# A change to a kernel

A Trainium2 kernel in Tile. Each change is traced through the code before it is run; then its result is given, and at the end why.

## The inputs

From the reference program:

~~~python
D_MODEL = 1024
BATCH = 1
SEQ = 512
DEPTH = 1
SSM_HEADS = 16
SSM_HEAD_DIM = 64
SSM_WIDTH = SSM_HEADS * SSM_HEAD_DIM
SSM_GROUPS = 2
SSM_STATE = 128
SSM_CONV = 4
SSM_CHUNK = 256
SSM_CONV_WIDTH = SSM_WIDTH + 2 * SSM_GROUPS * SSM_STATE
MLA_HEADS = 8
MLA_Q_RANK = 384
MLA_KV_RANK = 256
MLA_NOPE_DIM = 128
MLA_ROPE_DIM = 64
MLA_V_DIM = 128
MLA_WIDTH = MLA_HEADS * MLA_V_DIM
MIX_WIDTH = SSM_WIDTH + MLA_WIDTH
ATTN_BLOCK = 128
ROPE_THETA = 10000.0
IN_SPLITS = (SSM_WIDTH, SSM_CONV_WIDTH, SSM_HEADS, MLA_Q_RANK, MLA_KV_RANK, MLA_ROPE_DIM)
IN_WIDTH = sum(IN_SPLITS)
PEER_HEADS = 8
PEER_N_KEYS = 128
PEER_N_EXPERTS = PEER_N_KEYS ** 2
PEER_HALF_DIM = 128
PEER_TOPK = 16
PEER_TOKEN_BLOCK = 128
DEEPNORM_ALPHA = (2.0 * DEPTH) ** 0.25
DEEPNORM_BETA = (8.0 * DEPTH) ** -0.25
NORM_EPS = 1e-5
kernel_name = 'hybrid_ssd_mla_peer_block'
~~~

The reference program's inputs, by name, type and shape:

~~~text
x: float32 [1, 512, 1024]
ln_in_g: float32 [1024]
ln_in_b: float32 [1024]
w_in: float32 [1, 1024, 3280]
conv_w: float32 [1, 4, 1536]
conv_b: float32 [1, 1536]
dt_bias: float32 [1, 16]
a_log: float32 [1, 16]
d_skip: float32 [1, 16]
ssm_norm_g: float32 [1, 1024]
q_norm_g: float32 [1, 384]
w_q_b: float32 [1, 384, 1536]
kv_norm_g: float32 [1, 256]
w_kv_b: float32 [1, 256, 2048]
w_out: float32 [1, 2048, 1024]
ln_mix_g: float32 [1, 1024]
ln_mix_b: float32 [1, 1024]
w_query: float32 [1, 1024, 2048]
sub_keys: float32 [1, 8, 2, 128, 128]
u_table: float32 [1, 16384, 1024]
v_table: float32 [1, 16384, 1024]
ln_ffn_g: float32 [1, 1024]
ln_ffn_b: float32 [1, 1024]
~~~

## The kernel

This version passes the check below. Parts that the changes do not touch are left out, as marked.

~~~python
import math
from contextlib import ExitStack
import numpy as np
import concourse.bass as bass
import concourse.tile as tile
from concourse import mybir
from concourse._compat import with_exitstack
F32 = mybir.dt.float32
F32R = mybir.dt.float32r
F16 = mybir.dt.float16
BF16 = mybir.dt.bfloat16
I32 = mybir.dt.int32
U32 = mybir.dt.uint32
AF = mybir.ActivationFunctionType
OP = mybir.AluOpType
AX = mybir.AxisListType
PSUM = bass.MemoryType.PSUM
DRAM = bass.MemoryType.DRAM
S = 512
D = 1024
NB = 4
EPS = 1e-5
ALPHA = 2.0 ** 0.25
NEG = -1.0e30
SCALE = 192.0 ** -0.5
NT = 384
LEAD = 29
GSC = 2.0 ** 14
C_TRI, C_PQ, C_DK, C_RK = [i * 128 for i in range(4)]
C_COS = 512
C_SIN = C_COS + 512
C_END = C_SIN + 512
S_NT, S_NU, S_IO, S_IA, S_END = 0, 128, 256, 384, 640
P_CW, P_CB, P_LG, P_LB, P_QG, P_KG, P_SG, P_END = 0, 48, 60, 68, 76, 79, 81, 89
DBG = {}
@with_exitstack
def tile_block(ctx: ExitStack, tc: tile.TileContext, I, out):
    nc = tc.nc
    ctx.enter_context(tc.manual_schedule())
    V, A, T, G = nc.vector, nc.scalar, nc.tensor, nc.gpsimd
    opened = []
    def dump(name, ap):
        if name in DBG:
            nc.sync.dma_start(DBG[name], ap)
    def pool(name, bufs=1, **kw):
        p = tc.alloc_tile_pool(name=name, bufs=bufs, **kw)
        opened.append(p)
        return p
    def close(*ps):
        for p in ps:
            opened.remove(p)
            p.release()
    def mm3(ps, lh, ll, rh, rl, start, stop):
        T.matmul(ps, lh, rh, start=start, stop=False)
        T.matmul(ps, lh, rl, start=False, stop=False)
        T.matmul(ps, ll, rh, start=False, stop=stop)
    class Stream:
        def __init__(self, p, name, srcs, shape, raw=2, la=1, lo=None):
            self.lo = lo or (lambda n: V)
            self.p, self.name, self.srcs, self.shape, self.rawb, self.la = p, name, srcs, shape, raw, la
            self.raw, self.w, self.nl, self.ns = {}, {}, 0, 0
        def loads(self, m):
            while self.nl < min(m, len(self.srcs)):
                t = self.p.tile(self.shape, F32, name=self.name + "r", bufs=self.rawb)[:, :self.srcs[self.nl].shape[-1]]
                nc.sync.dma_start(t, self.srcs[self.nl])
                self.raw[self.nl] = t
                self.nl += 1
        def splits(self, m):
            while self.ns < min(m, len(self.srcs)):
# ... lines 70 to 73 left out
                h = self.p.tile(self.shape, F32R, name=self.name + "h", bufs=self.la + 1)[:, :w]
                l = self.p.tile(self.shape, F32R, name=self.name + "l", bufs=self.la + 1)[:, :w]
# ... lines 76 to 80 left out
        def get(self, n):
            self.w.pop(n - 1, None)
            self.splits(n + 1 + self.la)
            return self.w[n]
    def rsqrt(p, v, shape, tag):
        a = p.tile(shape, F32, name=tag + "a", bufs=2)
        b = p.tile(shape, F32, name=tag + "b", bufs=2)
        y = p.tile(shape, F32, name=tag + "y", bufs=2)
        V.tensor_scalar(a.bitcast(U32), v.bitcast(U32), 1, None, op0=OP.logical_shift_right)
        V.tensor_scalar(y.bitcast(U32), a.bitcast(U32), -1.0, float(0x5F3759DF), op0=OP.mult, op1=OP.add)
        for _ in range(3):
            V.scalar_tensor_tensor(a, y, -0.5, y, op0=OP.mult, op1=OP.mult)
            V.tensor_tensor(b, a, v, op=OP.mult)
            V.scalar_tensor_tensor(y, b, 1.5, y, op0=OP.add, op1=OP.mult)
        return y
    def norm_stats(p, t, tag):
        st = p.tile([128, 2, 6], F32, name=tag + "st", bufs=2)
        mv = p.tile([128, 2], F32, name=tag + "mv", bufs=2)
        ve = p.tile([128, 1], F32, name=tag + "ve", bufs=2)
        for i in range(2):
            V.bn_stats(st[:, i], t[:, i * 512:(i + 1) * 512])
        V.bn_aggr(mv, st.rearrange("p a b -> p (a b)"))
        V.tensor_scalar(ve, mv[:, 1:2], EPS, None, op0=OP.add)
        return mv, rsqrt(p, ve, [128, 1], tag)
    cst = pool("cst")
    cs2 = pool("cs2", side="right")
    C = cs2.tile([128, C_END], F32, name="C")
    PAR = cs2.tile([128, P_END], F32, name="PAR")
    HR = cs2.tile([128, 48], F32, name="HR")
    ident = cst.tile([128, 128], F32, name="ident")
    iotaE = cst.tile([128, 128, 8], F16, name="iotaE")
    iaE = cst.tile([128, 16, 16], F16, name="iaE")
# ... lines 113 to 115 left out
    idb = cs2.tile([128, 128], BF16, name="idb")
    nt4 = cs2.tile([128, 4, 128], BF16, name="nt4")
    nub = cs2.tile([128, 128], BF16, name="nub")
    ones = cs2.tile([128, 128], F32, name="ones")
    def rows(t, i):
        nc.sync.dma_start(t, bass.AP(tensor=I["rows"].tensor, offset=I["rows"].offset + i * D,
                                       ap=[[0, 128], [D, 2], [1, D]]))
    dram = pool("dram", space=DRAM)
    xsp = dram.tile([NB, 128, D], F32, name="xsp")
    gsp = dram.tile([NT // 64, 128, 128, 64], F32, name="gsp")
    wst = pool("wst")
    hp = pool("hp")
    HH = hp.tile([128, 8, S], F32R, name="HH")
    HL = hp.tile([128, 8, S], F32R, name="HL")
    xres = pool("xres")
    XH = xres.tile([128, NB, D], F32, name="XH")
    lat = pool("lat", side="right")
# ... lines 133 to 136 left out
    pa = lambda: psA.tile([128, 512], F32, name="pa")
    pb = lambda: psB.tile([128, 512], F32, name="pb")
    zt = ssd.tile([128, NB, D], F32, name="zt")
    lnp = pool("lnp")
    items, lo_eng = [], []
    def plan(srcs, eng=None):
        items.extend(srcs)
        lo_eng.extend([eng or V] * len(srcs))
    wo_ = [I["wo"][k] for k in range(16)]
    wqn_ = [I["wqn"][k * 128:(k + 1) * 128, e * 1024:(e + 1) * 1024] for e in range(2) for k in range(8)]
    ut_ = [I["ut"][i] for i in range(128)]
    plan([I["wf"][i] for i in range(13)] + [I["wz"][i] for i in range(8)] + [I["wf"][i] for i in range(13, 18)])
    plan([I["wqkv"][p][:, o:o + n] for p in range(4) for o, n in ((0, 896), (896, 640), (1536, 640))])
    plan(wo_)
    plan(wo_[:4])
    plan(wqn_, G)
    plan(wo_[4:], G)
    plan(wo_)
    plan([I["wqr"][m] for m in range(16)], G)
    plan(ut_[:LEAD], G)
    plan(wqn_, G)
    plan(ut_[LEAD:])
    win = Stream(wst, "wi", items, [128, 1024], raw=2, lo=lambda n: lo_eng[n])
    cnt = [0]
    def item():
        cnt[0] += 1
        return win.get(cnt[0] - 1)
    for b in range(NB):
        nc.sync.dma_start(XH[:, b], I["x"][b * 128:(b + 1) * 128, :])
# ... lines 166 to 169 left out
    C0 = lnp.tile([128, S_END], F32, name="C0")
# ... lines 171 to 175 left out
    mv4 = lnp.tile([128, NB, 2], F32, name="mv4")
    ve4 = lnp.tile([128, NB], F32, name="ve4")
    for b in range(NB):
        st6 = lnp.tile([128, 2, 6], F32, name="st6", bufs=2)
# ... lines 180 to 184 left out
    nm4 = lnp.tile([128, NB], F32, name="nm4")
# ... lines 186 to 192 left out
    for k in range(8):
        ps = pa() if k % 2 else pb()
        for b in range(NB):
            T.transpose(ps[:, b * 128:(b + 1) * 128], XH[:, b, k * 128:(k + 1) * 128], ident)
        ht = lnp.tile([128, S], F32, name="ht", bufs=2)
        A.activation(ht, ps, AF.Identity, bias=PAR[:, P_LB + k:P_LB + k + 1], scale=PAR[:, P_LG + k:P_LG + k + 1])
# ... lines 199 to 205 left out
    for b in range(NB):
        G.tensor_tensor(XH[:, b], XH[:, b], zt[:, 0], op=OP.mult)
        G.tensor_tensor(XH[:, b], XH[:, b], zt[:, 1], op=OP.add)
        G.dma_start(xsp[b], XH[:, b])
    close(lnp)
    xs = ssd.tile([128, NB, D], F32, name="xs")
    btok = ssd.tile([128, NB, 2, 128], F32, name="btok")
    bcT = ssd.tile([128, 4, S], F32, name="bcT")
    kd = lat.tile([128, S], F32, name="kd")
    qlh = lat.tile([128, 3, S], F32R, name="qlh")
    qll = lat.tile([128, 3, S], F32R, name="qll")
    kvh = lat.tile([128, 2, S], F32R, name="kvh")
    kvl = lat.tile([128, 2, S], F32R, name="kvl")
    kpe = [lat.tile([128, S], F32R, name=f"kpe{i}") for i in range(4)]
    wk = pool("wk")
    def proj(i):
        h, l = item()
        h = h.rearrange("p (k c) -> p k c", k=8)
        l = l.rearrange("p (k c) -> p k c", k=8)
        ps = pa()
        for k in range(8):
            mm3(ps, h[:, k], l[:, k], HH[:, k], HL[:, k], k == 0, k == 7)
        return ps
    cu, co = {}, {}
    def conv_a(i, ps):
        c = i - 1
        u = wk.tile([128, S + 3], F32, name="cu", bufs=2)
        a = wk.tile([128, S], F32, name="ca", bufs=3)
        V.memset(u[:, 0:3], 0.0)
        A.activation(u[:, 3:], ps, AF.Copy)
        w = lambda t: PAR[:, P_CW + c * 4 + t:P_CW + c * 4 + t + 1]
        V.tensor_scalar(a, u[:, 0:S], w(0), PAR[:, P_CB + c:P_CB + c + 1], op0=OP.mult, op1=OP.add)
        for t in range(1, 4):
            V.scalar_tensor_tensor(a, u[:, t:t + S], w(t), a, op0=OP.mult, op1=OP.add)
        cu[i] = a
    def conv_b(i):
        a = cu.pop(i)
        if i <= 4:
            o = bcT[:, i - 1]
        else:
            o = wk.tile([128, S], F32, name="co", bufs=2)
        A.activation(o, a, AF.Silu)
        co[i] = o
    def conv_c(i):
        o = co.pop(i)
        if i in (3, 4):
            return
        ps = pb()
        for c in range(NB):
            T.transpose(ps[:, c * 128:(c + 1) * 128], o[:, c * 128:(c + 1) * 128], ident)
        pv = ps.rearrange("p (c t) -> p c t", c=NB)
        if i <= 2:
            A.activation(btok[:, :, i - 1, :], pv, AF.Copy)
        else:
            A.activation(xs[:, :, (i - 5) * 128:(i - 4) * 128], pv, AF.Copy)
    dtt = ssw.tile([128, NB, 16], F32, name="dtt")
    nac = ssw.tile([128, NB, 16], F32, name="nac")
    eac = ssw.tile([128, NB, 16], F32, name="eac")
    dec_s = ssw.tile([128, NB, 16], F32, name="decs")
    cdec = ssw.tile([128, NB, 16], F32, name="cdec")
    aa = ssw.tile([128, NB, 16], F32, name="aa")
    ssq = ssw.tile([128, NB], F32, name="ssq")
    def dt_prep():
        ps = pb()
        for c in range(NB):
            T.transpose(ps[:, c * 16:(c + 1) * 16], kd[64:80, c * 128:(c + 1) * 128], ident[64:80, 64:80])
        t = [ssw.tile([128, NB, 16], F32, name=f"dp{i}") for i in range(5)]
        nA = ssw.tile([128, 16], F32, name="nA")
# ... lines 274 to 280 left out
        V.tensor_scalar(d, e, 2.0, None, op0=OP.add)
        V.reciprocal(r, d)
        V.tensor_tensor(e, e, r, op=OP.mult)
        V.tensor_tensor(d, e, e, op=OP.mult)
# ... lines 285 to 288 left out
        V.scalar_tensor_tensor(r, r, 2.0, e, op0=OP.mult, op1=OP.mult)
        V.scalar_tensor_tensor(dtt, x, 0.0, r, op0=OP.max, op1=OP.add)
# ... lines 291 to 293 left out
        ps = pb()
# ... lines 295 to 300 left out
        A.activation(f(eac), f(nac), AF.Exp, scale=-1.0)
# ... lines 302 to 308 left out
    def ssd_a(c, g):
        sl = slice(c * 128, (c + 1) * 128)
        if g == 0:
# ... lines 312 to 314 left out
            cbT = SD["cb"] = ssw.tile([128, 2, 128], F32, name="cbT")
            A.activation(cbT.rearrange("p a b -> p (a b)"), pc[:, :256], AF.Copy)
            SD["de"] = ssw.tile([128, 16, 128], F32, name="de")
# ... lines 318 to 330 left out
    def ssd_x(c):
        xdt = SD["xdt"] = ssw.tile([128, D], F32, name="xdt")
        V.tensor_tensor(hb(xdt), hb(xs[:, c]), dtt[:, c, :, None].to_broadcast([128, 16, 64]), op=OP.mult)
        if c < NB - 1:
            xdw = SD["xdw"] = ssw.tile([128, D], F32, name="xdw")
            V.tensor_tensor(hb(xdw), hb(xdt), dec_s[:, c, :, None].to_broadcast([128, 16, 64]), op=OP.mult)
        V.tensor_tensor(hb(xs[:, c]), hb(xs[:, c]), HR[:, 32:48, None].to_broadcast([128, 16, 64]), op=OP.mult)
    def ssd_off(c):
        y = xs[:, c]
        if c:
            for g in range(2):
                po = pb()
                T.matmul(po, bcT[:, 2 + g, c * 128:(c + 1) * 128], prev[0][:, g * 512:(g + 1) * 512],
                         start=True, stop=True)
                yo = ssw.tile([128, 512], F32, name="yo", bufs=2)
                V.tensor_tensor(hb(yo), hb(po), eac[:, c, g * 8:(g + 1) * 8, None].to_broadcast([128, 8, 64]), op=OP.mult)
                V.tensor_tensor(y[:, g * 512:(g + 1) * 512], y[:, g * 512:(g + 1) * 512], yo, op=OP.add)
    def ssd_y(c, g):
        y = xs[:, c]
        for q in (2 * g, 2 * g + 1):
            pd = pb()
            for h in range(4):
                hh = q * 4 + h
                T.matmul(pd[:, h * 128:(h + 1) * 128], SD["de"][:, hh],
                         SD["xdt"][:, (hh // 2) * 128:(hh // 2 + 1) * 128], start=True, stop=True)
            pv = bass.AP(tensor=pd.tensor, offset=pd.offset, ap=[pd.ap[0], [256, 2], [192, 2], [1, 64]])
            yv = y[:, q * 256:(q + 1) * 256].rearrange("p (a b q) -> p a b q", a=2, b=2)
            V.tensor_tensor(yv, yv, pv, op=OP.add)
    def ssd_s(c):
        nxt = ssw.tile([128, D], F32, name="prev", bufs=2)
        if c:
            V.tensor_tensor(hb(nxt), hb(prev[0]), cdec[:, c, :, None].to_broadcast([128, 16, 64]), op=OP.mult)
        for g in range(2):
            pS = pb()
            T.matmul(pS, btok[:, c, g], SD["xdw"][:, g * 512:(g + 1) * 512], start=True, stop=True)
            if c:
                V.tensor_tensor(nxt[:, g * 512:(g + 1) * 512], nxt[:, g * 512:(g + 1) * 512], pS, op=OP.add)
            else:
                A.activation(nxt[:, g * 512:(g + 1) * 512], pS, AF.Copy)
        prev[0] = nxt
    def gate(c):
        y = xs[:, c]
        V.tensor_tensor(y, y, zt[:, c], op=OP.mult)
        sc = ssw.tile([128, D], F32, name="xdw")
        A.activation(sc, y, AF.Square, accum_out=ssq[:, c:c + 1])
    def gate2(cs):
        n = len(cs)
        v = ssw.tile([128, n], F32, name=f"gv{n}", bufs=2)
        V.tensor_scalar(v, ssq[:, cs[0]:cs[0] + n], 1.0 / 1024, EPS, op0=OP.mult, op1=OP.add)
        rs = rsqrt(ssw, v, [128, n], f"rq{n}")
        for i, c in enumerate(cs):
            if i % 2:
                A.activation(xs[:, c], xs[:, c], AF.Copy, scale=rs[:, i:i + 1])
            else:
                V.tensor_scalar(xs[:, c], xs[:, c], rs[:, i:i + 1], None, op0=OP.mult)
    def rope(pool_, px, prot, tag):
        a = pool_.tile([128, S], F32, name=tag, bufs=2)
        b = pool_.tile([128, S], F32, name=tag, bufs=2)
        V.tensor_tensor(a, px, cosT, op=OP.mult)
        V.tensor_tensor(b, prot, sinT, op=OP.mult)
        V.tensor_tensor(a, a, b, op=OP.add)
        return a
    def k_rope():
        p1, p2 = pb(), pb()
        T.matmul(p1, C[0:64, C_DK:C_DK + 128], kd[0:64], start=True, stop=True)
        T.matmul(p2, C[0:64, C_RK:C_RK + 128], kd[0:64], start=True, stop=True)
        kr = rope(wk, p1, p2, "co")
        for e in range(2):
            a, z = slice(e * 64, e * 64 + 64), slice(64 - e * 64, 128 - e * 64)
            h, l = kpe[2 * e], kpe[2 * e + 1]
            V.memset(h[z].bitcast(F32), 0.0)
            V.memset(l[z].bitcast(F32), 0.0)
            A.activation(h[a], kr[a], AF.Copy)
            V.tensor_tensor(l[a], kr[a], h[a], op=OP.subtract)
    dp = dt_prep()
    for i in range(13):
        ps = proj(i)
# ... lines 408 to 431 left out
    def do(n):
        for f, *a in work[n]:
            f(*a)
# ... lines 435 to 454 left out
    def lat_sum(i):
        if i in (13, 16):
            pss[0] = pa()
        T.matmul(pss[0], ones, sqs.pop(i), start=i in (13, 16), stop=i in (15, 17))
    def lat_norm(i):
        n = 384 if i == 15 else 256
        r = wk2.tile([128, S], F32, name="rr")
        ve = wk2.tile([128, S], F32, name="sq", bufs=3)
        t2 = wk2.tile([128, S], F32, name="sq", bufs=3)
# ... lines 464 to 467 left out
        V.tensor_tensor(t2, t2, ve, op=OP.mult)
        V.scalar_tensor_tensor(r, t2, 1.5, r, op0=OP.add, op1=OP.mult)
        lo, hi, g0, oh, ol = (0, 3, P_QG, qlh, qll) if i == 15 else (3, 5, P_KG, kvh, kvl)
# ... lines 471 to 475 left out
    for i in range(13, 18):
        ps = proj(i)
        q = qraw[i - 13] = wk2.tile([128, S], F32, name=f"qr{i - 13}")
        A.activation(q, ps, AF.Copy)
        sqs[i] = wk2.tile([128, S], F32, name="sq", bufs=3)
# ... lines 481 to 490 left out
    mix = pool("mix")
    MH = mix.tile([128, 16, S], F32R, name="MH")
    ML = mix.tile([128, 16, S], F32R, name="ML")
    for k in range(8):
        ps = pa()
# ... lines 496 to 509 left out
    pp = lambda: psP.tile([128, 512], F32, name="pp")
    pt3 = [[ml.tile([128, 256], F32R, name=f"pt3{i}{j}") for j in range(2)] for i in range(2)]
# ... lines 512 to 515 left out
    def evac(ps, h, l):
        A.activation(h, ps, AF.Copy)
        V.tensor_tensor(l, ps, h, op=OP.subtract)
    def pair(nm, w=S, bufs=2):
        return (ml.tile([128, w], F32R, name=nm + "h", bufs=bufs), ml.tile([128, w], F32R, name=nm + "l", bufs=bufs))
    def mla_proj(h):
        p = h // 2
        if h % 2 == 0:
# ... lines 524 to 528 left out
            qx = ml.tile([128, S], F32, name="qx")
# ... lines 530 to 532 left out
            vh = ml.tile([128, NB, 256], F32R, name="vh", bufs=2)
            vl = ml.tile([128, NB, 256], F32R, name="vl", bufs=2)
# ... lines 535 to 554 left out
        ps = pp()
# ... lines 556 to 561 left out
        ps = pp()
# ... lines 563 to 568 left out
    def scores(h, qb):
# ... lines 570 to 572 left out
        ps = psS.tile([128, 512], F32, name="psc")
# ... lines 574 to 578 left out
        mx = ml.tile([128, 1], F32, name="mx", bufs=4)
        sm = ml.tile([128, 1], F32, name="sm", bufs=4)
        V.tensor_reduce(mx, ps[:, :n], axis=AX.X, op=OP.max)
        V.tensor_scalar(mx, mx, -SCALE, None, op0=OP.mult)
        P = ml.tile([128, S], F32, name="P", bufs=8)
# ... lines 584 to 587 left out
    TT = {}
    def p_tr(h, kb):
        ps = psT.tile([128, 512], F32, name="pt")
# ... lines 591 to 601 left out
    def p_v(h, kb):
        vh, vl = vv[h // 2]
        hs = slice((h % 2) * 128, (h % 2) * 128 + 128)
        if kb == 0:
            MO[h] = psO.tile([128, 512], F32, name="po")
        th, tl, q0 = TT.pop((h, kb))
        mm3(MO[h][:, q0:], vh[:, kb, hs], vl[:, kb, hs], th, tl, kb == 0, kb == 3)
        if kb == 3:
            evac(MO.pop(h), MH[:, 8 + h], ML[:, 8 + h])
    for _ in mla_proj(0):
# ... lines 612 to 622 left out
        for _ in g:
# ... lines 624 to 638 left out
    px = lambda: psX.tile([128, 512], F32, name="px")
    pw = lambda: psW.tile([128, 512], F32, name="pw")
    pu = lambda: psU.tile([128, 512], F32, name="pu")
    xt = pool("xt", side="right")
    XTH = xt.tile([128, 8, NT], F32R, name="XTH")
    XTL = xt.tile([128, 8, NT], F32R, name="XTL")
    rt = pool("rt", side="right")
    X3H = rt.tile([128, 8, 128], F32R, name="X3H")
    X3L = rt.tile([128, 8, 128], F32R, name="X3L")
    lnq = pool("lnq")
    ROW = lnq.tile([128, 2, D], F32, name="ROW")
    rows(ROW, 2)
    hres = {}
    def load_h(b):
        hres[b] = lnq.tile([128, D], F32, name="hres", bufs=2)
        nc.sync.dma_start(hres[b], xsp[b])
    def w_out_step(acc, bl, k):
        h, l = item()
        for b in bl:
            bs = slice(b * 128, (b + 1) * 128)
            for e in range(2):
                cs = slice(e * 512, (e + 1) * 512)
                mm3(acc[b, e], MH[:, k, bs], ML[:, k, bs], h[:, cs], l[:, cs], k == 0, k == 15)
    def ln_mix(b, acc):
        t = lnq.tile([128, D], F32, name="xm", bufs=2)
        for e in range(2):
            cs = slice(e * 512, (e + 1) * 512)
            V.scalar_tensor_tensor(t[:, cs], hres[b][:, cs], ALPHA, acc[b, e], op0=OP.mult, op1=OP.add)
        mv, rs = norm_stats(lnq, t, "lm")
        V.scalar_tensor_tensor(t, t, mv[:, 0:1], ROW[:, 0], op0=OP.subtract, op1=OP.mult)
        V.scalar_tensor_tensor(t, t, rs, ROW[:, 1], op0=OP.mult, op1=OP.add)
        nc.sync.dma_start(xsp[b], t)
        return t
    def xt_block(b, t):
        bs = slice(b * 128, (b + 1) * 128)
        for e in range(2):
            ps = px()
            for k in range(4):
                T.transpose(ps[:, k * 128:(k + 1) * 128], t[:, (e * 4 + k) * 128:(e * 4 + k + 1) * 128], ident)
            pv_ = ps.rearrange("p (k c) -> p k c", k=4)
            oh, ol = (X3H[:, e * 4:e * 4 + 4], X3L[:, e * 4:e * 4 + 4]) if b == 3 else \
                (XTH[:, e * 4:e * 4 + 4, bs], XTL[:, e * 4:e * 4 + 4, bs])
            A.activation(oh, pv_, AF.Copy)
            V.tensor_tensor(ol, pv_, oh, op=OP.subtract)
    SK = rt.tile([128, 16, 128], F32, name="SK")
    nc.sync.dma_start(SK.rearrange("p a b -> p (a b)"), I["skT"])
    sc, scb, qT = {}, {}, {}
    def w_query_fm(m):
        if m < 16:
            h, l = item()
            h = h.rearrange("p (k c) -> p k c", k=8)
            l = l.rearrange("p (k c) -> p k c", k=8)
            ps = pw()
            for k in range(8):
                mm3(ps[:, :256], h[:, k], l[:, k], XTH[:, k, 128:384], XTL[:, k, 128:384], k == 0, k == 7)
            qT[m] = rt.tile([128, 256], F32, name="qT", bufs=2)
            A.activation(qT[m], ps[:, :256], AF.Copy)
        if m > 0:
            m -= 1
            q = qT.pop(m)
            for e in range(2):
                b = 1 + e
                if m == 0:
                    sc[b] = rt.tile([128, 16, 128], F32, name="sc", bufs=2)
                if m % 4 == 0:
                    scb[b] = px()
                T.matmul(scb[b][:, (m % 4) * 128:(m % 4 + 1) * 128], q[:, e * 128:(e + 1) * 128], SK[:, m],
                         start=True, stop=True)
                if m % 4 == 3:
                    A.activation(sc[b][:, m - 3:m + 1].rearrange("p a b -> p (a b)"), scb[b], AF.Copy)
    def w_query_tm(b, pool_q):
        xh = (lambda k: (X3H[:, k], X3L[:, k])) if b == 3 else \
            (lambda k: (XTH[:, k, b * 128:(b + 1) * 128], XTL[:, k, b * 128:(b + 1) * 128]))
        sc[b] = rt.tile([128, 16, 128], F32, name="sc", bufs=2)
        pend = []
        def finish(hf, q):
            for e in range(2):
                ps = px()
                for k in range(4):
                    T.transpose(ps[:, k * 128:(k + 1) * 128], q[:, (e * 4 + k) * 128:(e * 4 + k + 1) * 128], ident)
                qt = rt.tile([128, 512], F32, name="qt", bufs=2)
                A.activation(qt, ps, AF.Copy)
                yield 0
                ps = px()
                m0 = hf * 8 + e * 4
                for k in range(4):
                    T.matmul(ps[:, k * 128:(k + 1) * 128], qt[:, k * 128:(k + 1) * 128], SK[:, m0 + k],
                             start=True, stop=True)
                A.activation(sc[b][:, m0:m0 + 4].rearrange("p a b -> p (a b)"), ps, AF.Copy)
                yield 0
        tail = iter(())
        for hf in range(2):
            acc = [pool_q(), pool_q()]
            for k in range(8):
                h, l = item()
                xh_, xl_ = xh(k)
                for e in range(2):
                    cs = slice(e * 512, (e + 1) * 512)
                    mm3(acc[e], xh_, xl_, h[:, cs], l[:, cs], k == 0, k == 7)
                if k % 2:
                    next(tail, None)
                yield 1.3
            q = rt.tile([128, D], F32, name="eq")
            for e in range(2):
                A.activation(q[:, e * 512:(e + 1) * 512], acc[e], AF.Copy)
            tail = finish(hf, q)
        for _ in tail:
            yield 0.3
    TV, TI, TS, PO = {}, {}, {}, {}
    def top16(src, w, val, idx, n):
        for g0 in range(0, n, 4):
            gs = range(g0, min(n, g0 + 4))
            t2 = {}
            for g in gs:
                V.max(val[:, g, 0:8], src(g))
            for g in gs:
                V.max_index(idx[:, g, 0:8], val[:, g, 0:8], src(g))
            for g in gs:
                t2[g] = rt.tile([128, 128], F32, name="t2", bufs=4)[:, :w]
                V.match_replace(t2[g], val[:, g, 0:8], src(g), NEG)
            for g in gs:
                V.max(val[:, g, 8:16], t2[g])
            for g in gs:
                V.max_index(idx[:, g, 8:16], val[:, g, 8:16], t2[g])
            yield len(gs) * 5 * (0.065 + w * 0.00105)
    def stage1(b):
        TV[b] = rt.tile([128, 16, 16], F32, name="tv", bufs=3)
        TI[b] = rt.tile([128, 16, 16], U32, name="ti", bufs=3)
        yield from top16(lambda g: sc[b][:, g], 128, TV[b], TI[b], 16)
        sc.pop(b)
    IJG = {}
    def stage2(b):
        tv = TV[b].rearrange("p (h e) a -> p h e a", e=2)
        cand = rt.tile([128, 8, 88], F32, name="cand")
        for c0, a0, na, w in ((0, 0, 1, 16), (16, 1, 3, 8), (40, 4, 12, 4)):
            sh = [128, 8, na, w]
            V.tensor_tensor(cand[:, :, c0:c0 + na * w].rearrange("p h (a b) -> p h a b", a=na),
                            tv[:, :, 0, a0:a0 + na, None].to_broadcast(sh),
                            tv[:, :, 1, None, 0:w].to_broadcast(sh), op=OP.add)
        yield 1.0
        ts = rt.tile([128, 8, 16], F32, name="ts", bufs=2)
        po = rt.tile([128, 8, 16], U32, name="po", bufs=2)
        yield from top16(lambda g: cand[:, g], 88, ts, po, 8)
        sm_ = lambda n, dt=F32: rt.tile([128, 128], dt, name=n)
        p3, p2, pf, a1, af, b1 = sm_("p3", U32), sm_("p2", U32), sm_("pf"), sm_("a1"), sm_("af"), sm_("b1")
        abf = rt.tile([128, 2, 128], F16, name="abf")
        pos = po.rearrange("p h k -> p (h k)")
        V.tensor_scalar(p3, pos, 3, None, op0=OP.logical_shift_right)
        V.tensor_scalar(p2, pos, 2, None, op0=OP.logical_shift_right)
        V.tensor_copy(pf, pos)
        V.tensor_scalar(a1, p3, -1.0, 0.0, op0=OP.add, op1=OP.max)
        V.scalar_tensor_tensor(af, p2, -6.0, a1, op0=OP.add, op1=OP.max)
        V.tensor_scalar(a1, af, 8.0, 8.0, op0=OP.mult, op1=OP.add)
        V.tensor_scalar(b1, af, 4.0, 24.0, op0=OP.mult, op1=OP.add)
        V.tensor_copy(abf[:, 0], af)
        V.tensor_tensor(a1, a1, b1, op=OP.min)
        V.tensor_scalar(b1, af, 0.0, 8.0, op0=OP.is_equal, op1=OP.mult)
        V.tensor_tensor(pf, pf, a1, op=OP.subtract)
        V.tensor_tensor(abf[:, 1], pf, b1, op=OP.add)
        ti = rt.tile([128, 2, 8, 16], F16, name="tif")
        V.tensor_copy(ti.rearrange("p e h a -> p h e a"), TI[b].rearrange("p (h e) a -> p h e a", e=2))
        yield 1.8
        ijg = rt.tile([128, 3, 8, 16], F32, name="ijg", bufs=2)
        eq = rt.tile([128, 16, 16, 16], F16, name="eq")
        sh = [128, 16, 16, 16]
        abv = abf.rearrange("p e (h k) -> p (e h) k", k=16)
        V.tensor_tensor(eq, abv[:, :, None, :].to_broadcast(sh), iaE[:, None].to_broadcast(sh), op=OP.is_equal)
        V.tensor_tensor(eq, eq, ti.rearrange("p e h a -> p (e h) a")[:, :, :, None].to_broadcast(sh), op=OP.mult)
        yield 6.6
        for w in (8, 4, 2):
            V.tensor_tensor(eq[:, :, :w], eq[:, :, :w], eq[:, :, w:2 * w], op=OP.add)
        V.tensor_tensor(ijg[:, 0:2].rearrange("p e h k -> p (e h) k"), eq[:, :, 0], eq[:, :, 1], op=OP.add)
        d = rt.tile([128, 8, 16], F32, name="dd")
        sm = rt.tile([128, 8], F32, name="smm")
        V.tensor_tensor(d, ts, ts[:, :, 0:1].to_broadcast([128, 8, 16]), op=OP.subtract)
        A.activation(d, d, AF.Exp)
        yield 2.7
        V.tensor_reduce(sm, d, axis=AX.X, op=OP.add)
        V.reciprocal(sm, sm)
        V.tensor_tensor(ijg[:, 2], d, sm[:, :, None].to_broadcast([128, 8, 16]), op=OP.mult)
        IJG[b] = ijg
        yield 0.6
    def build_g(b):
        ijg = IJG.pop(b)
        ps = pw()
        for e in range(3):
            T.transpose(ps[:, e * 128:(e + 1) * 128], ijg[:, e].rearrange("p h k -> p (h k)"), ident)
        ijT = gb.tile([128, 2, 128], F16, name="ijT", bufs=2)
        gT = gb.tile([128, 2, 128], F16, name="gT", bufs=2)
        A.activation(ijT.rearrange("p a b -> p (a b)"), ps[:, 0:256], AF.Copy)
        A.activation(gT[:, 0], ps[:, 256:384], AF.Copy, scale=GSC)
        V.scalar_tensor_tensor(gT[:, 1], ps[:, 256:384], GSC, gT[:, 0], op0=OP.mult, op1=OP.subtract)
        yield 0.4
        bc = [128, 128, 8]
        for g in range(16):
            t0 = g * 8
            if g % 8 == 0:
                stg = gb.tile([128, 128, 64], F32, name="stg")
            oj = gb.tile(bc, F16, name="oj", bufs=2)
            oi = gb.tile(bc, F16, name="oi", bufs=2)
            g1 = gb.tile(bc, F16, name="g1", bufs=2)
            V.tensor_tensor(oj, iotaE, ijT[:, 1, None, t0:t0 + 8].to_broadcast(bc), op=OP.is_equal)
            V.tensor_tensor(oi, iotaE, ijT[:, 0, None, t0:t0 + 8].to_broadcast(bc), op=OP.is_equal)
            V.tensor_tensor(g1, oi, gT[:, 1, None, t0:t0 + 8].to_broadcast(bc), op=OP.mult)
            V.tensor_tensor(oi, oi, gT[:, 0, None, t0:t0 + 8].to_broadcast(bc), op=OP.mult)
            yield 2.5
            for hf in range(2):
                ps = pw()
                for t in range(4):
                    tt = hf * 4 + t
                    T.matmul(ps[:, t * 128:(t + 1) * 128], oj[:, :, tt], oi[:, :, tt], start=True, stop=False)
                    T.matmul(ps[:, t * 128:(t + 1) * 128], oj[:, :, tt], g1[:, :, tt], start=False, stop=True)
                q0 = (t0 + hf * 4) % 64
                A.activation(stg[:, :, q0:q0 + 4].rearrange("p i t -> p t i"),
                             ps.rearrange("p (t i) -> p t i", t=4), AF.Copy, scale=1.0 / GSC)
            if g % 8 == 7:
                for q in range(4):
                    nc.sync.dma_start(gsp[b * 2 + g // 8][:, q * 32:(q + 1) * 32], stg[:, q * 32:(q + 1) * 32])
        yield 0.1
    acc0, acc1 = {}, {}
    def pump(g, us):
        if g is None:
            return False
        while us > 0:
            c = next(g, None)
            if c is None:
                return False
            us -= c
        return True
    def chain(*gs):
        for g in gs:
            yield from g
    load_h(0)
    load_h(1)
    acc = {(0, e): pu() for e in range(2)}
    for k in range(16):
        w_out_step(acc, (0,), k)
    x0 = ln_mix(0, acc)
    load_h(2)
    acc = {(b, e): pw() for b in (1, 2) for e in range(2)}
    for k in range(4):
        w_out_step(acc, (1, 2), k)
    xt_block(0, x0)
    for _ in w_query_tm(0, pu):
        pass
    fill = stage1(0)
    for k in range(4, 16):
        w_out_step(acc, (1, 2), k)
        pump(fill, 1.6)
    pump(fill, 1e9)
    x1 = ln_mix(1, acc)
    load_h(3)
    x2 = ln_mix(2, acc)
    fill = stage2(0)
    acc = {(3, e): pu() for e in range(2)}
    for k in range(16):
        w_out_step(acc, (3,), k)
        if k == 6:
            xt_block(1, x1)
        if k == 10:
            xt_block(2, x2)
    x3_ = ln_mix(3, acc)
    for m in range(5):
        w_query_fm(m)
        pump(fill, 2.0)
    xt_block(3, x3_)
    close(lnq)
    close(mix)
    ap_ = pool("act")
    gb = pool("gb")
    fill = chain(fill, build_g(0))
    for m in range(5, 17):
        w_query_fm(m)
        pump(fill, 2.6)
    ACT = {}
    def u_chunk(c):
        h, l = item()
        h = h.rearrange("p (k j) -> p k j", k=8)
        l = l.rearrange("p (k j) -> p k j", k=8)
        ps = pu()[:, :NT]
        for k in range(8):
            mm3(ps, h[:, k], l[:, k], XTH[:, k], XTL[:, k], k == 0, k == 7)
        ACT[c] = ap_.tile([128, NT], F32, name="act", bufs=LEAD)
        A.activation(ACT[c], ps, AF.Gelu)
    fill = chain(fill, stage1(1), stage1(2), stage2(1), build_g(1), stage2(2), build_g(2))
    more = True
    for uc in range(LEAD):
        more = pump(fill, 3.9)
        u_chunk(uc)
    uc = LEAD
    while more:
        more = pump(fill, 5.0)
    for _ in w_query_tm(3, pu):
        pass
    close(gb)
    close(psW)
    close(psX)
    psV = pool("psV", space=PSUM)
    va = [[psV.tile([128, 512], F32, name=f"va{b}{e}") for e in range(2)] for b in range(3)]
# ... lines 938 to 940 left out
    def load_g(q):
        if q < 32 and q not in gt:
            gt[q] = vst.tile([128, NT // 64, 4, 64], F32, name="gt", bufs=2)
            nc.sync.dma_start(gt[q], gsp[:, :, q * 4:(q + 1) * 4, :].rearrange("b j i t -> j b i t"))
    PP = {}
    def v_prep(c):
        load_g(c // 4)
        if c % 4 == 0:
            load_g(c // 4 + 1)
        a = ACT.pop(c)
        P = vst.tile([128, NT], F32, name="P", bufs=2)
        Ph = vst.tile([128, NT], F32R, name="Ph", bufs=2)
        Pl = vst.tile([128, NT], F32R, name="Pl", bufs=2)
        V.tensor_tensor(P.rearrange("p (b t) -> p b t", t=64), a.rearrange("p (b t) -> p b t", t=64),
                        gt[c // 4][:, :, c % 4, :], op=OP.mult)
        A.activation(Ph, P, AF.Copy)
        V.tensor_tensor(Pl, P, Ph, op=OP.subtract)
        PP[c] = (Ph, Pl)
        if c % 4 == 3:
            gt.pop(c // 4)
    def v_chunk(c):
        h, l = vs.get(c)
        if c + 1 < 128 and c + 1 in ACT:
            v_prep(c + 1)
        Ph, Pl = PP.pop(c)
        for b in range(3):
            bs = slice(b * 128, (b + 1) * 128)
            for e in range(2):
                cs = slice(e * 512, (e + 1) * 512)
                T.matmul(va[b][e], Ph[:, bs], h[:, cs], start=c == 0, stop=False)
                T.matmul(va[b][e], Ph[:, bs], l[:, cs], start=False, stop=False)
            for e in range(2):
                cs = slice(e * 512, (e + 1) * 512)
                T.matmul(va[b][e], Pl[:, bs], h[:, cs], start=False, stop=c == 127)
    X3 = {}
    def gather():
        yield from stage1(3)
        yield from stage2(3)
        ijg = IJG.pop(3)
        ix = gp_.tile([128, 128], I32, name="ix")
        f = lambda z: z.rearrange("p h k -> p (h k)")
        V.scalar_tensor_tensor(ix, f(ijg[:, 0]), 128.0, f(ijg[:, 1]), op0=OP.mult, op1=OP.add)
        g3 = gp_.tile([128, 128], F32, name="g3")
        V.tensor_copy(g3, f(ijg[:, 2]))
        yield 0.5
        close(rt)
        gp2 = X3["pool"] = pool("gp2", side="right")
        x3 = gp2.tile([128, D], F32, name="x3")
        nc.sync.dma_start(x3, xsp[3])
        hd = gp2.tile([128, 128], F32, name="hd")
        ac = [gp2.tile([128, D], F32, name=f"ac{i}") for i in range(2)]
        V.memset(ac[0], 0.0)
        V.memset(ac[1], 0.0)
        R = {}
        def fetch(s):
            if s < 256:
                R[s] = gp2.tile([128, D], F32, name="row", bufs=3)
                G.indirect_dma_start(out=R[s], out_offset=None, in_=I["u"] if s < 128 else I["v"],
                                     in_offset=bass.IndirectOffsetOnAxis(ap=ix[:, s % 128:s % 128 + 1], axis=0))
        fetch(0)
        fetch(1)
        for s in range(256):
            fetch(s + 2)
            r = R.pop(s)
            if s < 128:
                V.scalar_tensor_tensor(r, r, 1.0, x3, op0=OP.mult, op1=OP.mult, accum_out=hd[:, s:s + 1])
                if s == 127:
                    A.activation(hd, hd, AF.Gelu)
                    yield 0.2
                    V.tensor_tensor(hd, hd, g3, op=OP.mult)
            else:
                V.scalar_tensor_tensor(ac[s % 2], r, hd[:, s - 128:s - 127], ac[s % 2], op0=OP.mult, op1=OP.add)
            yield 1.2
        V.tensor_tensor(ac[0], ac[0], ac[1], op=OP.add)
        V.scalar_tensor_tensor(ac[0], x3, ALPHA, ac[0], op0=OP.mult, op1=OP.add)
        X3["t"] = ac[0]
        yield 2.3
    gp_ = pool("gp")
    fill = gather()
    vc = 0
    v_prep(0)
    while vc < 128:
        if uc < 128:
            u_chunk(uc)
            uc += 1
            pump(fill, 1.4)
        v_chunk(vc)
        vc += 1
        pump(fill, 2.0)
    pump(fill, 1e9)
    close(gp_)
    close(vst)
    close(ap_)
    fin = pool("fin")
    R2 = fin.tile([128, 2, D], F32, name="R2")
    rows(R2, 4)
    xr = {}
    for b in range(3):
        xr[b] = fin.tile([128, D], F32, name=f"xr{b}")
# ... lines 1040 to 1055 left out
def _host(inp):
# ... lines 1057 to 1092 left out
    c[:, C_COS:C_COS + 512] = np.tile(np.cos(ang).T.astype(f), (4, 1))
    c[:, C_SIN:C_SIN + 512] = np.tile(np.concatenate([-np.sin(ang).T, np.sin(ang).T]).astype(f), (2, 1))
# ... lines 1095 to 1115 left out
def kernel(**inputs):
    import concourse.bacc as bacc
    from concourse.bass_utils import run_bass_kernel_spmd
    arrays = _host(inputs)
    nc = bacc.Bacc("TRN2", target_bir_lowering=False, num_devices=1)
    ins = {k: nc.dram_tensor(k, v.shape, mybir.dt.from_np(v.dtype), kind="ExternalInput").ap() for k, v in arrays.items()}
    out = nc.dram_tensor("out_0_dram", (S, D), F32, kind="ExternalOutput").ap()
    with tile.TileContext(nc) as tc:
        tile_block(tc, ins, out)
    r = run_bass_kernel_spmd(nc, [arrays], core_ids=[0])
    return r.results[0]["out_0_dram"].reshape(1, S, D)
~~~

## The check

Each version is built for the chip and then run in the instruction-level simulator with its race detector on. The run must end, and the outputs must be finite and agree with the reference within bounds. A version can fail by a data race, a semaphore race, a deadlock, NaN or inf, wrong values, a read of memory that it has not written, or a refusal by the build. The simulator fills memory that was never written with NaN and refuses most reads of bytes that still belong to an earlier tile. Tile gives a tile its slot at its first write; tiles of one tag take their slots in the order in which the code first writes them, while other ready work may be reordered; a deadlock over slots is found when the kernel is built.

## Change 1, to the kernel above

~~~diff
--- before.py
+++ after.py
@@ -24,7 +24,8 @@
 NEG = -1.0e30
 SCALE = 192.0 ** -0.5
 NT = 384
-LEAD = 29
+LEAD = 38
+UPOOL = 34
 GSC = 2.0 ** 14
 C_TRI, C_PQ, C_DK, C_RK = [i * 128 for i in range(4)]
 C_COS = 512
@@ -148,15 +149,12 @@
     plan([I["wf"][i] for i in range(13)] + [I["wz"][i] for i in range(8)] + [I["wf"][i] for i in range(13, 18)])
     plan([I["wqkv"][p][:, o:o + n] for p in range(4) for o, n in ((0, 896), (896, 640), (1536, 640))])
     plan(wo_)
-    plan(wo_[:4])
-    plan(wqn_, G)
-    plan(wo_[4:], G)
     plan(wo_)
     plan([I["wqr"][m] for m in range(16)], G)
-    plan(ut_[:LEAD], G)
-    plan(wqn_, G)
-    plan(ut_[LEAD:])
-    win = Stream(wst, "wi", items, [128, 1024], raw=2, lo=lambda n: lo_eng[n])
+    plan(wqn_)
+    plan(ut_[:UPOOL], G)
+    plan(ut_[UPOOL:])
+    win = Stream(wst, "wi", items, [128, 1024], raw=3, lo=lambda n: lo_eng[n])
     cnt = [0]
     def item():
         cnt[0] += 1
@@ -211,13 +209,13 @@
     xs = ssd.tile([128, NB, D], F32, name="xs")
     btok = ssd.tile([128, NB, 2, 128], F32, name="btok")
     bcT = ssd.tile([128, 4, S], F32, name="bcT")
-    kd = lat.tile([128, S], F32, name="kd")
     qlh = lat.tile([128, 3, S], F32R, name="qlh")
     qll = lat.tile([128, 3, S], F32R, name="qll")
     kvh = lat.tile([128, 2, S], F32R, name="kvh")
     kvl = lat.tile([128, 2, S], F32R, name="kvl")
     kpe = [lat.tile([128, S], F32R, name=f"kpe{i}") for i in range(4)]
     wk = pool("wk")
+    kd = wk.tile([128, S], F32, name="kd")
     def proj(i):
         h, l = item()
         h = h.rearrange("p (k c) -> p k c", k=8)
@@ -643,14 +641,12 @@
     XTH = xt.tile([128, 8, NT], F32R, name="XTH")
     XTL = xt.tile([128, 8, NT], F32R, name="XTL")
     rt = pool("rt", side="right")
-    X3H = rt.tile([128, 8, 128], F32R, name="X3H")
-    X3L = rt.tile([128, 8, 128], F32R, name="X3L")
-    lnq = pool("lnq")
+    lnq = pool("lnq", side="right")
     ROW = lnq.tile([128, 2, D], F32, name="ROW")
     rows(ROW, 2)
     hres = {}
     def load_h(b):
-        hres[b] = lnq.tile([128, D], F32, name="hres", bufs=2)
+        hres[b] = lnq.tile([128, D], F32, name="hres", bufs=3)
         nc.sync.dma_start(hres[b], xsp[b])
     def w_out_step(acc, bl, k):
         h, l = item()
@@ -660,7 +656,7 @@
                 cs = slice(e * 512, (e + 1) * 512)
                 mm3(acc[b, e], MH[:, k, bs], ML[:, k, bs], h[:, cs], l[:, cs], k == 0, k == 15)
     def ln_mix(b, acc):
-        t = lnq.tile([128, D], F32, name="xm", bufs=2)
+        t = lnq.tile([128, D], F32, name="xm", bufs=3)
         for e in range(2):
             cs = slice(e * 512, (e + 1) * 512)
             V.scalar_tensor_tensor(t[:, cs], hres[b][:, cs], ALPHA, acc[b, e], op0=OP.mult, op1=OP.add)
@@ -680,8 +676,6 @@
                 (XTH[:, e * 4:e * 4 + 4, bs], XTL[:, e * 4:e * 4 + 4, bs])
             A.activation(oh, pv_, AF.Copy)
             V.tensor_tensor(ol, pv_, oh, op=OP.subtract)
-    SK = rt.tile([128, 16, 128], F32, name="SK")
-    nc.sync.dma_start(SK.rearrange("p a b -> p (a b)"), I["skT"])
     sc, scb, qT = {}, {}, {}
     def w_query_fm(m):
         if m < 16:
@@ -690,33 +684,32 @@
             l = l.rearrange("p (k c) -> p k c", k=8)
             ps = pw()
             for k in range(8):
-                mm3(ps[:, :256], h[:, k], l[:, k], XTH[:, k, 128:384], XTL[:, k, 128:384], k == 0, k == 7)
-            qT[m] = rt.tile([128, 256], F32, name="qT", bufs=2)
-            A.activation(qT[m], ps[:, :256], AF.Copy)
+                mm3(ps[:, :NT], h[:, k], l[:, k], XTH[:, k], XTL[:, k], k == 0, k == 7)
+            qT[m] = rq.tile([128, NT], F32, name="qT", bufs=2)
+            A.activation(qT[m], ps[:, :NT], AF.Copy)
         if m > 0:
             m -= 1
             q = qT.pop(m)
-            for e in range(2):
-                b = 1 + e
-                if m == 0:
-                    sc[b] = rt.tile([128, 16, 128], F32, name="sc", bufs=2)
+            for b in range(3):
                 if m % 4 == 0:
-                    scb[b] = px()
-                T.matmul(scb[b][:, (m % 4) * 128:(m % 4 + 1) * 128], q[:, e * 128:(e + 1) * 128], SK[:, m],
+                    scb[b] = pu() if b == 2 else px()
+                T.matmul(scb[b][:, (m % 4) * 128:(m % 4 + 1) * 128], q[:, b * 128:(b + 1) * 128], SK[:, m],
                          start=True, stop=True)
                 if m % 4 == 3:
-                    A.activation(sc[b][:, m - 3:m + 1].rearrange("p a b -> p (a b)"), scb[b], AF.Copy)
+                    t = rq.tile([128, 4, 128], F32, name="sc", bufs=6)
+                    A.activation(t.rearrange("p a b -> p (a b)"), scb[b], AF.Copy)
+                    for i in range(4):
+                        sc[b, m - 3 + i] = t[:, i]
     def w_query_tm(b, pool_q):
-        xh = (lambda k: (X3H[:, k], X3L[:, k])) if b == 3 else \
-            (lambda k: (XTH[:, k, b * 128:(b + 1) * 128], XTL[:, k, b * 128:(b + 1) * 128]))
-        sc[b] = rt.tile([128, 16, 128], F32, name="sc", bufs=2)
-        pend = []
+        s3 = rt.tile([128, 16, 128], F32, name="s3")
+        for i in range(16):
+            sc[b, i] = s3[:, i]
         def finish(hf, q):
             for e in range(2):
                 ps = px()
                 for k in range(4):
                     T.transpose(ps[:, k * 128:(k + 1) * 128], q[:, (e * 4 + k) * 128:(e * 4 + k + 1) * 128], ident)
-                qt = rt.tile([128, 512], F32, name="qt", bufs=2)
+                qt = rq.tile([128, 512], F32, name="qt", bufs=2)
                 A.activation(qt, ps, AF.Copy)
                 yield 0
                 ps = px()
@@ -724,61 +717,59 @@
                 for k in range(4):
                     T.matmul(ps[:, k * 128:(k + 1) * 128], qt[:, k * 128:(k + 1) * 128], SK[:, m0 + k],
                              start=True, stop=True)
-                A.activation(sc[b][:, m0:m0 + 4].rearrange("p a b -> p (a b)"), ps, AF.Copy)
+                A.activation(s3[:, m0:m0 + 4].rearrange("p a b -> p (a b)"), ps, AF.Copy)
                 yield 0
         tail = iter(())
         for hf in range(2):
             acc = [pool_q(), pool_q()]
             for k in range(8):
                 h, l = item()
-                xh_, xl_ = xh(k)
+                xh_, xl_ = X3H[:, k], X3L[:, k]
                 for e in range(2):
                     cs = slice(e * 512, (e + 1) * 512)
                     mm3(acc[e], xh_, xl_, h[:, cs], l[:, cs], k == 0, k == 7)
                 if k % 2:
                     next(tail, None)
                 yield 1.3
-            q = rt.tile([128, D], F32, name="eq")
+            q = rq.tile([128, D], F32, name="q")
             for e in range(2):
                 A.activation(q[:, e * 512:(e + 1) * 512], acc[e], AF.Copy)
             tail = finish(hf, q)
         for _ in tail:
             yield 0.3
     TV, TI, TS, PO = {}, {}, {}, {}
-    def top16(src, w, val, idx, n):
-        for g0 in range(0, n, 4):
-            gs = range(g0, min(n, g0 + 4))
-            t2 = {}
-            for g in gs:
-                V.max(val[:, g, 0:8], src(g))
-            for g in gs:
-                V.max_index(idx[:, g, 0:8], val[:, g, 0:8], src(g))
-            for g in gs:
-                t2[g] = rt.tile([128, 128], F32, name="t2", bufs=4)[:, :w]
-                V.match_replace(t2[g], val[:, g, 0:8], src(g), NEG)
-            for g in gs:
-                V.max(val[:, g, 8:16], t2[g])
-            for g in gs:
-                V.max_index(idx[:, g, 8:16], val[:, g, 8:16], t2[g])
-            yield len(gs) * 5 * (0.065 + w * 0.00105)
-    def stage1(b):
-        TV[b] = rt.tile([128, 16, 16], F32, name="tv", bufs=3)
-        TI[b] = rt.tile([128, 16, 16], U32, name="ti", bufs=3)
-        yield from top16(lambda g: sc[b][:, g], 128, TV[b], TI[b], 16)
-        sc.pop(b)
+    def top16(src, w, val, idx, gs):
+        t2 = {}
+        for g in gs:
+            V.max(val[:, g, 0:8], src(g))
+        for g in gs:
+            V.max_index(idx[:, g, 0:8], val[:, g, 0:8], src(g))
+        for g in gs:
+            t2[g] = rt.tile([128, 128], F32, name="t2", bufs=4)[:, :w]
+            V.match_replace(t2[g], val[:, g, 0:8], src(g), NEG)
+        for g in gs:
+            V.max(val[:, g, 8:16], t2[g])
+        for g in gs:
+            V.max_index(idx[:, g, 8:16], val[:, g, 8:16], t2[g])
+        return len(gs) * 5 * (0.065 + w * 0.00105)
     IJG = {}
-    def stage2(b):
-        tv = TV[b].rearrange("p (h e) a -> p h e a", e=2)
-        cand = rt.tile([128, 8, 88], F32, name="cand")
+    def stage1(b, q):
+        if q == 0:
+            TV[b] = rt.tile([128, 16, 16], F32, name="tv", bufs=4)
+            TI[b] = rt.tile([128, 16, 16], U32, name="ti", bufs=4)
+            TS[b] = rt.tile([128, 8, 16], F32, name="ts", bufs=4)
+            PO[b] = rt.tile([128, 8, 16], U32, name="po", bufs=4)
+        yield top16(lambda g: sc[b, g], 128, TV[b], TI[b], range(4 * q, 4 * q + 4))
+        tv = TV[b].rearrange("p (h e) a -> p h e a", e=2)[:, 2 * q:2 * q + 2]
+        cand = rt.tile([128, 2, 88], F32, name="cand", bufs=3)
         for c0, a0, na, w in ((0, 0, 1, 16), (16, 1, 3, 8), (40, 4, 12, 4)):
-            sh = [128, 8, na, w]
+            sh = [128, 2, na, w]
             V.tensor_tensor(cand[:, :, c0:c0 + na * w].rearrange("p h (a b) -> p h a b", a=na),
                             tv[:, :, 0, a0:a0 + na, None].to_broadcast(sh),
                             tv[:, :, 1, None, 0:w].to_broadcast(sh), op=OP.add)
-        yield 1.0
-        ts = rt.tile([128, 8, 16], F32, name="ts", bufs=2)
-        po = rt.tile([128, 8, 16], U32, name="po", bufs=2)
-        yield from top16(lambda g: cand[:, g], 88, ts, po, 8)
+        yield 0.4 + top16(lambda g: cand[:, g - 2 * q], 88, TS[b], PO[b], range(2 * q, 2 * q + 2))
+    def stage2(b):
+        ts, po = TS[b], PO[b]
         sm_ = lambda n, dt=F32: rt.tile([128, 128], dt, name=n)
         p3, p2, pf, a1, af, b1 = sm_("p3", U32), sm_("p2", U32), sm_("pf"), sm_("a1"), sm_("af"), sm_("b1")
         abf = rt.tile([128, 2, 128], F16, name="abf")
@@ -798,7 +789,7 @@
         ti = rt.tile([128, 2, 8, 16], F16, name="tif")
         V.tensor_copy(ti.rearrange("p e h a -> p h e a"), TI[b].rearrange("p (h e) a -> p h e a", e=2))
         yield 1.8
-        ijg = rt.tile([128, 3, 8, 16], F32, name="ijg", bufs=2)
+        ijg = rt.tile([128, 3, 8, 16], F32, name="ijg", bufs=3)
         eq = rt.tile([128, 16, 16, 16], F16, name="eq")
         sh = [128, 16, 16, 16]
         abv = abf.rearrange("p e (h k) -> p (e h) k", k=16)
@@ -868,48 +859,46 @@
     def chain(*gs):
         for g in gs:
             yield from g
-    load_h(0)
-    load_h(1)
-    acc = {(0, e): pu() for e in range(2)}
+    def chain(*gs):
+        for g in gs:
+            yield from g
+    for b in range(3):
+        load_h(b)
+    acc = {(b, e): pu() if b == 0 else pw() for b in range(3) for e in range(2)}
     for k in range(16):
-        w_out_step(acc, (0,), k)
-    x0 = ln_mix(0, acc)
-    load_h(2)
-    acc = {(b, e): pw() for b in (1, 2) for e in range(2)}
-    for k in range(4):
-        w_out_step(acc, (1, 2), k)
-    xt_block(0, x0)
-    for _ in w_query_tm(0, pu):
-        pass
-    fill = stage1(0)
-    for k in range(4, 16):
-        w_out_step(acc, (1, 2), k)
-        pump(fill, 1.6)
-    pump(fill, 1e9)
-    x1 = ln_mix(1, acc)
-    load_h(3)
-    x2 = ln_mix(2, acc)
-    fill = stage2(0)
+        w_out_step(acc, (0, 1, 2), k)
+    xm = {}
+    for b in range(3):
+        xm[b] = ln_mix(b, acc)
+        if b == 0:
+            load_h(3)
     acc = {(3, e): pu() for e in range(2)}
     for k in range(16):
         w_out_step(acc, (3,), k)
-        if k == 6:
-            xt_block(1, x1)
-        if k == 10:
-            xt_block(2, x2)
-    x3_ = ln_mix(3, acc)
-    for m in range(5):
+        if k in (7, 10, 13):
+            xt_block(k // 3 - 2, xm[k // 3 - 2])
+    close(mix)
+    rq = pool("rq")
+    X3H = rq.tile([128, 8, 128], F32R, name="X3H")
+    X3L = rq.tile([128, 8, 128], F32R, name="X3L")
+    SK = rq.tile([128, 16, 128], F32, name="SK")
+    nc.sync.dma_start(SK.rearrange("p a b -> p (a b)"), I["skT"])
+    xm[3] = ln_mix(3, acc)
+    fill = iter(())
+    for m in range(17):
         w_query_fm(m)
-        pump(fill, 2.0)
-    xt_block(3, x3_)
-    close(lnq)
-    close(mix)
+        if m == 4:
+            xt_block(3, xm[3])
+            close(lnq)
+        if m % 4 == 0 and m:
+            fill = chain(fill, *[stage1(b, m // 4 - 1) for b in range(3)])
+        pump(fill, 3.9)
+    fill = chain(fill, stage2(0), stage2(1), stage2(2))
+    for _ in w_query_tm(3, pu):
+        pump(fill, 1.4)
+    close(rq)
     ap_ = pool("act")
     gb = pool("gb")
-    fill = chain(fill, build_g(0))
-    for m in range(5, 17):
-        w_query_fm(m)
-        pump(fill, 2.6)
     ACT = {}
     def u_chunk(c):
         h, l = item()
@@ -920,16 +909,15 @@
             mm3(ps, h[:, k], l[:, k], XTH[:, k], XTL[:, k], k == 0, k == 7)
         ACT[c] = ap_.tile([128, NT], F32, name="act", bufs=LEAD)
         A.activation(ACT[c], ps, AF.Gelu)
-    fill = chain(fill, stage1(1), stage1(2), stage2(1), build_g(1), stage2(2), build_g(2))
+    fill = chain(fill, build_g(0), build_g(1), build_g(2))
     more = True
-    for uc in range(LEAD):
+    uc = 0
+    while uc < LEAD and more:
         more = pump(fill, 3.9)
         u_chunk(uc)
-    uc = LEAD
+        uc += 1
     while more:
         more = pump(fill, 5.0)
-    for _ in w_query_tm(3, pu):
-        pass
     close(gb)
     close(psW)
     close(psX)
@@ -972,9 +960,10 @@
             for e in range(2):
                 cs = slice(e * 512, (e + 1) * 512)
                 T.matmul(va[b][e], Pl[:, bs], h[:, cs], start=False, stop=c == 127)
-    X3 = {}
+    X3, GS = {}, [-1, 0]
     def gather():
-        yield from stage1(3)
+        for q in range(4):
+            yield from stage1(3, q)
         yield from stage2(3)
         ijg = IJG.pop(3)
         ix = gp_.tile([128, 128], I32, name="ix")
@@ -1000,6 +989,9 @@
         fetch(0)
         fetch(1)
         for s in range(256):
+            GS[0] = s
+            if s == 0:
+                yield 0.1
             fetch(s + 2)
             r = R.pop(s)
             if s < 128:
@@ -1019,14 +1011,24 @@
     fill = gather()
     vc = 0
     v_prep(0)
+    more = True
     while vc < 128:
+        w = 1.0
         if uc < 128:
             u_chunk(uc)
             uc += 1
-            pump(fill, 1.4)
+            w = 2.0
         v_chunk(vc)
         vc += 1
-        pump(fill, 2.0)
+        if GS[0] < 0:
+            more = pump(fill, 1.7 * w)
+        else:
+            left = (128 - uc) * 2 + (128 - vc - (128 - uc))
+            want = 256 - max(0.0, 256 * (left - 8) / GS[1])
+            while more and GS[0] < want:
+                more = pump(fill, 0.1)
+        if GS[0] >= 0 and GS[1] == 0:
+            GS[1] = (128 - uc) * 2 + (128 - vc - (128 - uc)) - 8
     pump(fill, 1e9)
     close(gp_)
     close(vst)
~~~

### Trace

1. Inventory, in diff order.
 - `LEAD` 29→38 (`act` bufs); new `UPOOL = 34`.
 - Item plan: one second `wo_`, then `wqr`, `wqn_` (now split on V), `ut_`; `raw=3`.
 - `kd` moves from `lat` to `wk`.
 - `X3H`, `X3L`, `SK`, `qT`, `qt`, `q`, `sc` go to a new left pool `rq`; `lnq` goes right; `hres` and `xm` get 3 bufs.
 - `w_query_fm` covers three blocks (384 columns) and takes a third bank from `pu`.
 - `w_query_tm` serves block 3 only, through `s3` in `rt`.
 - `top16` becomes a plain function; `stage1(b, q)` works on quarters; `ijg` has 3 bufs.
 - The main sequence, the u loop and the pacing of `gather` (`GS`) are rewritten.

2. Item order against consumption. `w_out_step(acc, (0, 1, 2), k)` takes 16 `wo_`, block 3 takes 16 more, `w_query_fm` m=0..15 takes 16 `wqr` (m=16 takes none), `w_query_tm(3, pu)` takes 2×8 `wqn_`, and `u_chunk` takes 128. The plan lists 16, 16, 16, 16, 34+94 in that order. It agrees. The body of `splits` is partly left out; only the raw depth changes there.

3. PSUM. Six accumulators: two from `pu`, four from `pw`, the same numbers live as before (two `pu` for block 0, four `pw` for blocks 1 and 2). Block 3 then takes two `pu`, free once `ln_mix(0)` has read them. In `w_query_fm`, m=0 touches no `pu`. At m=1, `scb[2] = pu()` follows `ln_mix(3)`, which read both block 3 banks. The other two banks are `px`, held two at a time before as well. `xt_block(3)` needs `px` after call m=4, in which the decremented m is 3 and all three `scb` are evacuated; the next `scb` are taken at call m=5. No bank is kept across that point. A 384-column fp32 output is 1536 bytes, inside one 2 KiB bank.

4. Do the four `start=True` matmuls in one `scb` bank harm each other? The Trainium skill's PSUM page says `first_mm` clears bits over the bank, not data. The groups use disjoint columns and are single matmuls, so none accumulates after another's clear. This closes.

5. Transposes. `k in (7, 10, 13)` with `k // 3 - 2`: 7→0, 10→1, 13→2. `XTH` is complete for columns 0..383 before `w_query_fm(0)`. `X3H` is named in `xt_block` only in the branch for b == 3, called at m=4 after `rq` has made it. `xm` has three slots; `ln_mix(3)` needs block 0's slot, whose last reads are emitted at k=7. `hres[3]` reuses block 0's slot after `ln_mix(0)`, where `load_h(3)` is placed.

6. `sc` slots: 6, three per round. Rounds are written at calls m=4, 8, 12, 16. Is round 0 read in code before round 2 takes its slots? `top16` on four groups costs 20·(0.065+0.1344)=3.99; the second step is 0.4+10·(0.065+0.0924)=1.97. With `pump(fill, 3.9)`: m=4 emits one step; m=5 and m=6 emit two each (total 5); m=7 emits the sixth and finds the end. Round 1 likewise ends at m=11 and round 2 at m=15. Round 2 is written at m=12 and round 3 at m=16, both after the readers of their slots.

7. `close(rq)` while stage1 is pending? At m=16 one step of round 3 is emitted, leaving five. `w_query_tm` yields 16 times plus 4 in the last tail; every `pump(fill, 1.4)` emits at least one step while steps remain. Five pumps finish the reads of `sc`; fifteen remain for `stage2`, which uses `rt` tiles and `iaE` from `cst`, none of `rq`. So nothing in `rq` is read after the close. `q` has one slot: the tail of half 0 is advanced at k=1,3,5,7, and its last transposes of `q` are emitted at the third advance, before half 1 writes `q`.

8. Shapes of stage1. `tv[..., 2q:2q+2]` covers groups 4q..4q+3, just filled. `cand` columns are 16+24+48=88, all written. `src` is `cand[:, g - 2 * q]`, index 0 or 1; results go to `TS[b][:, g]`, g in 2q..2q+1, so q=0..3 fills all eight heads before `stage2`. `tv`, `ti`, `ts`, `po` have four slots for four blocks. `ijg`: three live; the fourth comes in `gather`, after every `build_g` has popped its own.

9. Pool order. Right: `xt`, `rt`, `lnq`; `lnq` closes at m=4, `rt` in `gather`. Left: `mix` closes with nothing printed above it once `lnq` is right; `rq` then opens and closes before `act` and `gb`. Last reads of `MH` and `ML` are emitted in the block 3 loop ahead of `close(mix)`. `s3` in `rt` lives until `gather` has read it.

10. Space. `rt` falls: old 8+8+16+2+4+2+3+3+2.75+1+1+3+1+3+8+0.5≈66 KiB; new 8+2+4+4+2+2+2.1+3+1+4.5+8+0.5≈41. With `act` and `gb` open the change is +13.5 (`act`) +4 (`wst`) −25, about 7.6 KiB less. With `mix` open: `lnq` +8, `wst` +4, `rt` −25, less again. `rq` is about 39 KiB in place of 64. In the MLA phase it is +4 −2, and in the SSD phase +4; those totals cannot be formed because `ssw`, `ml` and others are partly left out. That remains an open risk.

11. `kd` in `wk`: the readers are `k_rope`, which itself allocates "co" from `wk`, and the transposes at the head of `dt_prep`. The write of `kd` and the close of `wk` are in left-out lines. The printed use in `k_rope` needs `wk` open.

12. u loop. `build_g` steps are 0.4, 16×2.5, 0.1; a pump of 3.9 emits two 2.5 steps, so about 26 trips end the chain, below 38. `uc` stays near 26 and `more` is False, so all `gsp` writes precede the first `load_g`. In the v loop `u_chunk(uc)` runs before `v_chunk(vc)`, keeping c+1 in `ACT`; about 27 live tiles fit 38 slots. At vc=127 `c + 1 < 128` stops the prep.

13. `GS` pacing. Does the division meet zero? `GS[1]` is set at the end of the trip in which `GS[0]` becomes ≥ 0. Stage 1 to the index step costs about 24+12 at 3.4 or more a trip, so vc is near 10, `left` near 206 and `GS[1]` near 198. When left ≤ 8, `want` is 256 while `GS[0]` stops at 255; the inner loop ends through `more` False. The added `yield 0.1` at s=0 comes with rows 0 and 1 fetched; `fetch(2)` takes the third slot.

14. Operands. The split on V replaces G for `wqn_`, both SBUF elementwise. `SK` is loaded by DMA in `rq` before its first matmul at m=1. `GpSimd` gains no PSUM operand.

15. Weighing: no fault found. The riskiest new access is the read of `sc` slices held in `rq` by delayed generators; it is closed by `pump(fill, 1.4)` running 20 times for five pending steps. The remaining doubt is space in the early phases from `raw=3`. The version is expected to pass.

Verdict before the run: it passes the check (chance of passing: 83 in 100).

### Result

The version passed the check.

## Why change 1 passed

A near version deadlocked:

~~~text
DeadlockException: Deadlock detected!
Tile eq_5322 (needed by I-5323, InstTensorTensor from kernel.py::796) is waiting for a slot of tag 'eq' (without tag= or offset=, a tile's tag is its name) of pool 'rt' (bufs=1); all of that tag's slots are held by eq_5261.
Tile wir_5329 (needed by I-5330, InstDMACopy from kernel.py::66) is waiting for a slot of tag 'wir' (without tag= or offset=, a tile's tag is its name) of pool 'wst' (bufs=3); all of that tag's slots are held by wir_5245, wir_5270, wir_5306.
If the tiles on a line above must be live at the same time, raise bufs= for their tag or give some of them another tag.
  line 1125, in kernel: with tile.TileContext(nc) as tc:
~~~

From that version to this one:

~~~diff
--- before.py
+++ after.py
@@ -732,5 +732,5 @@
                     next(tail, None)
                 yield 1.3
-            q = rt.tile([128, D], F32, name="eq")
+            q = rq.tile([128, D], F32, name="q")
             for e in range(2):
                 A.activation(q[:, e * 512:(e + 1) * 512], acc[e], AF.Copy)
~~~

The most fragile place is `w_query_tm(3, pu)` with `pump(fill, 1.4)` between its steps. The line that keeps it right is `q = rq.tile([128, D], F32, name="q")`.

In the near version that tile was `rt.tile(..., name="eq")`. It shared the single slot of tag `eq` with `eq` in `stage2`.

By the printed costs, half 0's `q` is made after the eighth pump. Pump 10, after k=1 of half 1, emits the second `eq` of `stage2`. The last transposes of `q` are emitted only at k=5. The tile `eq_5322`, written by an InstTensorTensor, therefore waits for `eq_5261`, likely that `q`.

The rest of the cycle is likely this. That write stands on VectorE ahead of the `wqn_` splits, which this change moved from `G` to `V`. The split for k=2 was emitted at k=1, ahead of pump 10, since `get` splits one item ahead. Without the later splits the matmuls of k=3 and later cannot run, so the transposes behind them cannot free `q`. The unsplit loads keep all three `wir` slots, as the message's second line shows.

With its own tag in `rq`, `q` never holds up `stage2`. The old kernel drained the query generator without pumping, which kept the two uses of `eq` apart.

The message states the rule: tiles of one tag share its slots, so two that must be live together need more `bufs` or separate tags.

On a chip. No chip run of this version is shown, and a pass in the simulator leaves that open.

The trace in hindsight. The forecast was right. Step 7 came nearest: it followed the tail of half 0 and found that `q` has one slot, freed at the third advance. It never compared the new name with the old `eq`, nor asked what a `stage2` tile pumped in between would wait for, so the decisive line was not named.

Two rough counts are off. Step 12's "about 26 trips" is 25. Step 13's "vc near 10", "left near 206" and "near 198" recount to 8, 215 and 207. Neither changes its conclusion.

Step 10 left the early space totals open, and step 11 rested on left-out lines for `kd`. The pass settles both for the build and the simulator.

To carry over. When generators are newly interleaved, check every single-buffered tag they share: a tile held until later TensorE work blocks the other generator's write, and with it, under `tc.manual_schedule()`, any weight splits queued behind that write on the same engine.
